# A change to a kernel

A Trainium2 kernel in raw Bass. Each change is traced through the code before it is run; then its result is given, and at the end why.

## The inputs

From the reference program:

~~~python
D_MODEL = 1024
BATCH = 1
SEQ = 256
DEPTH = 1
CHUNK = 64
EPS = 1e-6
NEG_BIG = -1e30
HG_HEADS = 8
HG_DK = 128
HG_DV = 128
HG_QK = HG_HEADS * HG_DK
HG_W = HG_HEADS * HG_DV
ML_HEADS = 4
ML_DQK = 128
ML_DV = 256
ML_CONV = 4
ML_QK = ML_HEADS * ML_DQK
ML_W = ML_HEADS * ML_DV
MB_HEADS = 16
MB_P = 64
MB_GROUPS = 4
MB_N = 128
MB_CONV = 4
MB_W = MB_HEADS * MB_P
MB_CONV_DIM = MB_W + 2 * MB_GROUPS * MB_N
D_FF = 2816
FFN_CONV = 3
N_BRANCH = 3
IN_SPLITS = (HG_QK, HG_QK, HG_W, HG_W,
             2 * ML_QK, ML_W, 2 * ML_HEADS, ML_W,
             MB_W, MB_CONV_DIM, MB_HEADS,
             N_BRANCH * D_MODEL)
N_IN = sum(IN_SPLITS)
DEPTH_2 = 2
GRID_W = 64
CTX_LEN = 256
A_WIDTH = D_MODEL // 4
A_GROUPS = 4
A_GDIM = A_WIDTH // A_GROUPS
CHUNK_2 = 128
B_HEAD_DIM = 64
B_HEADS = (D_MODEL // 2) // B_HEAD_DIM
B_KV_HEADS = B_HEADS // 4
B_WIDTH = B_HEADS * B_HEAD_DIM
WINDOW = 128
BLOCK = 128
C_V_DIM = 64
C_QK_DIM = C_V_DIM // 2
C_HEADS = (D_MODEL // 4) // C_V_DIM
def setup_inputs(seed=0):
    out = dict(first_inputs(seed))
    for name, value in second_inputs(seed + 1).items():
        if name != "x":
            out[name + "_2"] = value
    return out
def setup_inputs(seed=0):
    import zlib
    import numpy as np
    out = dict(_drawn_inputs(seed))
    spreads = {}
    factors = {'hg_norm_g': 3.815,
     'ml_conv_b': 8.0,
     'ml_norm_g': 4.073,
     'mb_conv_b': 4.33,
     'ffn_conv_b': 4.489,
     'b_ada_2': 4.096,
     'norm1_g_2': 8.0,
     'norm2_g_2': 8.0,
     'a_bs_2': 8.0,
     'b_qnorm_2': 8.0,
     'b_knorm_2': 8.0,
     'b_sink_2': 8.0,
     'c_qnorm_2': 8.0,
     'c_knorm_2': 8.0,
     'c_lam_2': 8.0,
     'c_subln_2': 64.0,
     'conv_b_2': 8.0}
    for name, (base, spread) in spreads.items():
        noise = np.random.default_rng([zlib.crc32(name.encode()), seed]).standard_normal(out[name].shape)
        drawn = base * np.exp(spread * noise) if base else spread * noise
        out[name] = jnp.asarray(drawn.astype(out[name].dtype))
    for name, factor in factors.items():
        out[name] = (out[name] * factor).astype(out[name].dtype)
    return out
~~~

## The kernel

This version passes the check below. Parts that the changes do not touch are left out, as marked.

~~~python
from contextlib import ExitStack, contextmanager
import numpy as np
import concourse.bass as bass
from concourse import mybir
F32 = mybir.dt.float32
F32R = mybir.dt.float32r
U8 = mybir.dt.uint8
ALU = mybir.AluOpType
ACT = mybir.ActivationFunctionType
AX = mybir.AxisListType
P = 128
D = 1024
DT = D // P
S = 256
# ... lines 15 to 23 left out
UNIT = 256
# ... lines 25 to 28 left out
LAYERS = 2
ARENA = 16896
HYBRID = 16640 + DT * 80
class Signal:
    def __init__(self, handle):
        self.handle, self.base, self.total = handle, 0, 0
    def one(self):
        self.total += 1
        return self.handle, 1
# ... lines 38 to 40 left out
    def at(self, n):
        return self.handle, self.base + n
# ... lines 43 to 51 left out
ROW_RIDES = {"out": (1, 2), "up0": (1, 3, 5, 6, 8, 10), "down0": (0, 1, 3, 4, 6), "up1": (0, 2, 4, 6, 8, 10), "down1": (0, 1, 3, 4, 5)}
assert sum(len(v) for v in ROW_RIDES.values()) == N_ADA * P // UNIT
class Core:
    def __init__(self, nc, ctx):
        self.nc, self.ctx, self.signals = nc, ctx, {}
        self.psum = ctx.enter_context(nc.psum_tensor("acc_psum", [P, 8, BANK], F32))
        self.ring = self.sbuf("ring", [P, RING, SLOT])
        self.loaded = [self.sig(f"weights_loaded_{i}") for i in range(RING)]
        self.high, self.low = (self.sbuf(n, [P, 2, SLOT], F32R) for n in ("w_high", "w_low"))
        self.high_ready = self.sig("weights_high_ready")
        self.low_ready = {e: self.sig(f"weights_low_ready_{e}") for e in ("pool", "dve")}
        self.stream = []
        self.released = self.sides = 0
        self.taken = 0
    def sbuf(self, name, shape, dt=F32):
        return self.ctx.enter_context(self.nc.sbuf_tensor(name + "_sb", shape, dt))
    def sig(self, name):
        if name not in self.signals:
            self.signals[name] = Signal(self.ctx.enter_context(self.nc.semaphore(name)))
        return self.signals[name]
# ... lines 72 to 81 left out
    def wait_loaded(self, eng, c):
        eng.wait_ge(self.loaded[c % RING].handle, 16 * (c // RING + 1))
    def place(self, g):
        split = [c for c, (_, y) in enumerate(self.stream) if y]
# ... lines 86 to 93 left out
    def split_high(self, act, g):
        c = self.place(g)
        if c is None:
            return
        self.wait_loaded(act, c)
        for piece in self.pieces(c):
            self.nc.scalar.activation(self.high[:, g % 2, piece], self.ring[:, c % RING, piece], ACT.Copy)\
                .then_inc(*self.high_ready.one())
    def split_low(self, eng, g, by):
# ... lines 103 to 105 left out
        for i, piece in enumerate(self.pieces(c)):
            eng.wait_ge(self.high_ready.handle, 2 * g + i + 1)
            eng.tensor_tensor(self.low[:, g % 2, piece], self.ring[:, c % RING, piece],
                              self.high[:, g % 2, piece].bitcast(F32), ALU.subtract).then_inc(*self.low_ready[self.stream[c][1]].one())
    def wait_parts(self, pe, g, k, kt):
        if k in (0, (kt + 1) // 2):
            handle, before = self.low_parts(self.place(g))
            pe.wait_ge(handle, before + (1 if k == 0 else 2))
    def release(self, sp, g, side=None):
        c1 = self.place(g)
        c1 = len(self.stream) - 1 if c1 is None else c1
        for c in range(self.released, c1 + 1):
            if self.stream[c][1]:
                handle, before = self.low_parts(c)
                sp.wait_ge(handle, before + 2)
            else:
                self.sides += 1
                sp.wait_ge(*side.multiplied.at(self.sides))
            self.load(sp, c + RING)
        self.released = c1 + 1
    def parts(self, g, kt, n):
        v = lambda t: t[:, g % 2, 0:kt * n].rearrange("p (k n) -> p k n", k=kt)
        return v(self.high), v(self.low)
def product(nc, out, stationary, moving, start, stop):
    (sh, sl), (mh, ml) = stationary, moving
    nc.tensor.matmul(out, sh, mh, start=start, stop=False)
    nc.tensor.matmul(out, sh, ml, start=False, stop=False)
    return nc.tensor.matmul(out, sl, mh, start=False, stop=stop)
# ... lines 134 to 140 left out
class Modulation:
    GROUPS = 4
    RESULTS = UNIT
    def __init__(self, core, cond, select, bias, result, sums):
        self.core, self.cond, self.select, self.bias, self.result, self.sums = core, cond, select, bias, result, sums
        self.taken = 0
        self.multiplied, self.copied, self.summed = (core.sig(n) for n in ("mod_multiplied", "mod_copied", "mod_summed"))
    def multiply(self, pe, n, c):
        core, slot = self.core, self.core.ring[:, c % RING, :].rearrange("p (k n) -> p k n", k=DT)
# ... lines 150 to 159 left out
    def copy(self, dve, n):
# ... lines 161 to 163 left out
        self.core.nc.vector.tensor_copy(self.sums[:, n % 2, :], self.core.psum[:, 7, 0:UNIT]).then_inc(*self.copied.one())
    def reduce(self, pe, n, m):
        core = self.core
# ... lines 167 to 176 left out
        ps = self.core.psum[:, 7, self.RESULTS + 2 * t0:self.RESULTS + 2 * t1].rearrange("p (t s) -> p t s", s=2)
        return nc.vector.tensor_tensor(self.result[:, t0:t1, :], ps, self.bias[:, t0:t1, :].broadcast_to([P, t1 - t0, 2]), ALU.add)
class RowModulation:
    def __init__(self, core, bias, result):
        self.core, self.bias, self.result = core, bias, result
        self.taken = 0
        self.multiplied, self.rows_ready, self.rows_in = (core.sig(n) for n in ("rows_multiplied", "cond_rows_ready", "cond_rows_loaded"))
    def dot(self, dve, n, c):
        core, slot = self.core, self.core.ring[:, c % RING, :].rearrange("p (j k) -> p j k", j=2)
# ... lines 186 to 188 left out
        else:
            dve.wait_ge(self.multiplied.handle, n)
# ... lines 191 to 196 left out
class Stream:
    def __init__(self, s, gain, shift, squares, weights=None, own=True):
        self.s, self.gain, self.shift, self.squares, self.weights, self.own = s, gain, shift, squares, weights, own
        self.cols = slice(s * S, (s + 1) * S)
# ... lines 201 to 204 left out
class TokenNorm:
    def __init__(self, core, name, X, H, streams, ident, bank):
        self.core, self.X, self.H, self.streams, self.ident, self.bank = core, X, H, streams, ident, bank
# ... lines 208 to 215 left out
        self.before = {id(x): x.total for x in [self.squared, self.summed, self.rooted, self.turned, self.spread_out, self.folded]
                       + self.valued + self.highed + self.lowed}
    def at(self, signal, n):
        return signal.handle, self.before[id(signal)] + n
    def square(self, act, p):
        for st in self.owners:
            self.core.nc.scalar.activation(st.pair(p), self.X[:, 2 * p:2 * p + 2, st.cols], ACT.Square).then_inc(*self.squared.one())
    def fold(self, dve, p):
        if not self.folds or p not in (1, 2):
            return
        dve.wait_ge(*self.at(self.squared, len(self.owners) * (p + 1)))
        if p == 2:
            dve.wait_ge(*self.at(self.folded, len(self.owners)))
        for st in self.owners:
            self.core.nc.vector.tensor_tensor(st.squares[:, 0, :], st.squares[:, 0, :], st.squares[:, p, :], ALU.add)\
                .then_inc(*self.folded.one())
    def sums(self, pe, p):
        core = self.core
# ... lines 234 to 245 left out
        core = self.core
# ... lines 247 to 256 left out
        core = self.core
# ... lines 258 to 262 left out
    def root(self, act, *biases):
        core, per = self.core, self.n // len(biases)
        act.wait_ge(*self.at(self.summed, 1))
        for i, bias in enumerate(biases):
            ins = core.nc.scalar.activation(self.tokens[:, i * per:(i + 1) * per], core.psum[:, self.bank, i * per:(i + 1) * per],
                                            ACT.Sqrt, scale=1.0 / D, bias=bias)
        ins.then_inc(*self.rooted.one())
    def reciprocal(self, dve):
        dve.wait_ge(*self.at(self.rooted, 1))
        self.core.nc.vector.reciprocal(self.tokens, self.tokens).then_inc(*self.turned.one())
    def spread(self, pe):
        core = self.core
        pe.wait_ge(*self.at(self.turned, 1))
        for c in range(self.n):
            mm = core.nc.tensor.matmul(core.psum[:, self.bank, c * P:(c + 1) * P], self.tokens[:, c:c + 1].broadcast_to([P, P]),
                                       self.ident, start=True, stop=True, skip_group_check=True)
        mm.then_inc(*self.spread_out.one())
    def spread_row(self, k):
        return self.core.psum[:, self.bank, k * S:(k + 1) * S]
    def value(self, dve, t, k=0):
        st = self.streams[k]
        if t == 0:
            dve.wait_ge(*self.at(self.spread_out, 1))
        self.core.nc.vector.scalar_tensor_tensor(st.v(t), self.X[:, t, st.cols], st.gain(t), self.spread_row(k), ALU.mult, ALU.mult)\
            .then_inc(*self.valued[k].one())
    def high(self, act, t, k=0):
        st = self.streams[k]
        act.wait_ge(*self.at(self.valued[k], t + 1))
        out = self.H[0][:, t, st.cols]
        if st.shift is None:
            ins = self.core.nc.scalar.activation(out, st.v(t), ACT.Copy)
        else:
            ins = self.core.nc.scalar.activation(out, st.v(t), ACT.Identity, bias=st.shift(t))
        ins.then_inc(*self.highed[k].one())
    def low(self, eng, t, k=0):
        st = self.streams[k]
        eng.wait_ge(*self.at(self.highed[k], t + 1))
        out, high = self.H[1][:, t, st.cols], self.H[0][:, t, st.cols].bitcast(F32)
        if st.shift is None:
            ins = eng.tensor_tensor(out, st.v(t), high, ALU.subtract)
        else:
            ins = eng.scalar_tensor_tensor(out, st.v(t), st.shift(t), high, ALU.add, ALU.subtract)
        ins.then_inc(*self.lowed[k].one())
    def parts(self, dve):
        for t in range(DT + 1):
            for k in range(len(self.streams)):
                if t < DT:
                    self.value(dve, t, k)
                if t >= 1:
                    self.low(dve, t - 1, k)
    def highs(self, act):
        for t in range(DT):
            for k in range(len(self.streams)):
                self.high(act, t, k)
# ... lines 317 to 322 stand in the diff
    def act(self, act, n):
        pass
    def dve(self, dve, link, n):
        pass
    def sp(self, sp, t):
        pass
class NormBehind(Hook):
    def __init__(self, norm, written, pairs):
        self.norm, self.written, self.pairs = norm, written, pairs
    def pe(self, pe, n):
        if n - 1 in self.pairs:
            self.norm.sums(pe, self.pairs[n - 1])
    def act(self, act, n):
        if n - 1 in self.pairs:
            p = self.pairs[n - 1]
            act.wait_ge(*self.written.at(2 * p + 2))
            self.norm.square(act, p)
# ... lines 340 to 342 left out
class ContextAhead(Hook):
    def __init__(self, norm, eps):
        self.norm, self.eps = norm, eps
    def pe(self, pe, n):
        if 2 <= n < 6:
            self.norm.sums(pe, n - 2)
        if n == 7:
            self.norm.spread(pe)
    def act(self, act, n):
        if n == 1:
            act.wait_ge(self.norm.core.sig("context_ready").handle, 16)
        if 1 <= n < 5:
            self.norm.square(act, n - 1)
        if n == 6:
            self.norm.root(act, self.eps)
        if 9 <= n < 13:
            for t in (2 * n - 18, 2 * n - 17):
                self.norm.high(act, t)
# ... lines 361 to 371 left out
class AttentionAhead(Hook):
    def __init__(self, core, i, adaM, pv, rows=None):
        self.core, self.i, self.adaM, self.pv, self.rows = core, i, adaM, pv, rows
        self.lam_init = 0.8 - 0.6 * float(np.exp(-0.3 * i))
        self.steps = core.sig("lambda_steps")
    def act(self, act, n):
        if n == 2:
            lamc = self.core.lam
            act.wait_ge(*self.steps.at(1))
            self.core.nc.scalar.activation(lamc[:, 0:2], lamc[:, 0:2], ACT.Exp).then_inc(*self.steps.one())
    def dve(self, dve, link, n):
        core, nc, pv, lamc, scratch = self.core, self.core.nc, self.pv, self.core.lam, self.core.lam[:, 4:]
# ... lines 384 to 389 left out
        if n == (1 if self.i == 0 else 6):
            gains = core.mod_gains
            if self.rows:
                dve.wait_ge(*self.rows.multiplied.at(len(ROW_RIDES["down1"])))
# ... lines 394 to 407 left out
class Store(Hook):
    def __init__(self, core, out, X, written):
        self.core, self.out, self.X, self.written, self.stored = core, out, X, written, core.sig("output_stored")
    def sp(self, sp, t):
        sp.wait_ge(*self.written.at(t + 1))
        sp.dma_start(self.out[t * P:(t + 1) * P, :], self.X[:, t, 0:S]).then_inc(*self.stored.dma())
class BranchNorm:
    def __init__(self, core, b, src, gain, gate, roots, per_root, Y):
        self.core, self.b, self.src, self.gain, self.gate, self.roots, self.per, self.Y = core, b, src, gain, gate, roots, per_root, Y
        self.root0 = (0, 4, 6)[b]
        self.squared, self.summed, self.rooted, self.valued, self.high, self.low = (core.sig("branch_" + n) for n in (
            "squared", "summed", "rooted", "valued", "high_ready", "low_ready"))
    def square(self, act, p):
        flat = self.src[:, 2 * p:2 * p + 2, :]
        out = self.core.norm_sq[:, p, :].rearrange("p (a b) -> p a b", a=2)
        self.core.nc.scalar.activation(out, flat, ACT.Square).then_inc(*self.squared.one())
    def sums(self, pe, p, bank):
        nc, psum, sq = self.core.nc, self.core.psum, self.core.norm_sq
        pe.wait_ge(*self.squared.at(4 * self.b + p + 1))
        if self.per == 1:
            mm = nc.tensor.matmul(psum[:, bank, :], self.core.ones[:, :], sq[:, p, :], start=True, stop=True)
        else:
            for i in range(2):
                mm = nc.tensor.matmul(psum[:, bank, p % 2 * S:(p % 2 + 1) * S], self.core.ones[:, :], sq[:, p, i * S:(i + 1) * S],
                                      start=(i == 0), stop=(i == 1), skip_group_check=True)
        mm.then_inc(*self.summed.one())
    def root(self, act, r, bank):
        act.wait_ge(*self.summed.at(4 * self.b + (r + 1) * self.per))
        self.core.nc.scalar.activation(self.roots[r], self.core.psum[:, bank, :], ACT.Sqrt, scale=1.0 / (P * self.per),
                                       bias=self.core.eps[:, 0:1]).then_inc(*self.rooted.one())
    def reciprocal(self, dve, link, r):
        dve.wait_ge(*self.rooted.at(self.root0 + r + 1))
        link(self.core.nc.vector.reciprocal(self.roots[r], self.roots[r]))
    def value(self, dve, link, p):
# ... lines 442 to 452 left out
    def part_high(self, act, p):
        act.wait_ge(*self.valued.at(4 * self.b + p + 1))
        self.core.nc.scalar.activation(self.Y[0][:, 2 * p:2 * p + 2, :], self.src[:, 2 * p:2 * p + 2, :], ACT.Copy)\
            .then_inc(*self.high.one())
    def part_low(self, dve, p):
        dve.wait_ge(*self.high.at(4 * self.b + p + 1))
        self.core.nc.vector.tensor_tensor(self.Y[1][:, 2 * p:2 * p + 2, :], self.src[:, 2 * p:2 * p + 2, :],
                                          self.Y[0][:, 2 * p:2 * p + 2, :].bitcast(F32), ALU.subtract).then_inc(*self.low.one())
def pack_columns(items):
    at, n = {}, 0
    for name, w in items:
        at[name] = (n, w)
# ... lines 465 to 478 left out
def build(nc, a, out):
    with ExitStack() as ctx:
        core = Core(nc, ctx)
        sb, sig = core.sbuf, core.sig
        par = sb("par", [P, PAR_N])
        con = sb("con", [P, CON_N])
        X = sb("X", [P, DT, 2 * S])
        H = tuple(sb(n, [P, DT, 2 * S], F32R) for n in ("h_high", "h_low"))
        core.ones = sb("ones", [P, P])
        core.eps = sb("eps", [P, 4 + LAYERS])
        core.norm_sq = sb("norm_sq", [P, 4, 512])
        core.norm_rt = sb("norm_rt", [P, 2048])
        core.norm_tokens = sb("norm_tokens", [P, 8])
        core.first_gain, core.first_weight = (sb(n, [P, DT])[:, :] for n in ("first_gain", "first_weight"))
# ... lines 493 to 497 left out
        core.gate_columns = sb("gate_columns", [P, ST, 3, MB_H])
        core.mod_gains = sb("mod_gains", [P, 2, DT, 2])
        core.lam = sb("lam", [P, 4 + 64])
# ... lines 501 to 512 left out
        ident = cn("ident")
# ... lines 514 to 520 left out
        def add(name, idx, low, first, rides=()):
# ... lines 522 to 546 left out
        with nc.Block() as core.block:
# ... lines 548 to 559 left out
            def _(dve):
                nc.vector.memset(core.ones[:, :], 1.0)
                spread = [(1 - 0.8 + 0.6 * float(np.exp(-0.3 * i))) ** -2 for i in range(LAYERS)]
# ... lines 563 to 566 left out
            def arena(name):
                with nc.sbuf_tensor(name, [P, HYBRID], F32) as core.arena:
# ... lines 569 to 572 left out
            norm2 = TokenNorm(core, "second", X, H, [Stream(0, lambda t: pr("norm2", t), None, core.norm_sq)], ident, 3)
            with arena("arena_hybrid"):
                hybrid_block(core, a, X, H, pr, pv, cn, con, view, ident, causal, small, mod, norm2)
            def norms_of(i):
                gains, rt = core.mod_gains, core.norm_rt[:, :].rearrange("p (a b) -> p a b", a=4)
                shift = lambda s_: lambda t: adaM[i][:, t, s_:s_ + 1]
                ctx = Stream(1, lambda t: gains[:, 0, t, 1:2], shift(1), core.norm_sq)
                if i == 0:
                    own = Stream(0, lambda t: core.first_gain[:, t:t + 1], shift(0), rt, core.first_weight)
                    return (TokenNorm(core, "stream", X, H, [own, Stream(0, None, None, rt, own=False)], ident, 6),
                            TokenNorm(core, "context", X, H, [ctx], ident, 7))
                return TokenNorm(core, "stream", X, H, [ctx, Stream(0, lambda t: gains[:, 0, t, 0:1], shift(0), rt)], ident, 6), None
            written = sig("proj_bank_free")
            xnorm, cnorm = norms_of(0)
            feed_forward(core, "1", X, H, S, norm2, lambda k, t: pr("ff_w", k * 44 + t), lambda t: pr("ff_b", t), 2,
                         lambda i, ps: nc.vector.tensor_tensor(X[:, i, 0:S], ps[:, 0:S], X[:, i, 0:S], ALU.add),
                         (4, 5, 6, 0, 1, 2, 7, 3), {}, sig("unit_done"), (2, 3, 4, 5, 0, 1),
                         [[NormBehind(xnorm, written, {4 * p + 3: p for p in range(4)}), ContextAhead(cnorm, core.eps[:, 0:1]),
                           AttentionAhead(core, 0, adaM[0], pv)]])
            for i in range(LAYERS):
# ... lines 593 to 600 stand in the diff
                        return ins
                    return f
                side = None if last else rows
                with arena(f"arena_attention{i}"):
                    joined = attention_layer(core, a, i, X, H, pr, pv, cn, view, ident, small, adaM[i], xnorm,
                                             [written.at(n) for n in (-3, -2)])
                with ExitStack() as held:
# ... lines 608 to 618 stand in the diff
                    else:
# ... lines 620 to 627 stand in the diff
def hybrid_block(core, a, X, H, pr, pv, cn, con, view, ident, causal, small, mod, norm2):
    nc, sig, psum = core.nc, core.sig, core.psum
    W8 = DT * S
    flat = lambda t: t.rearrange("p a b -> p (a b)")
    Y = tuple(p[:, :, S:2 * S] for p in H)
    spare = X[:, :, S:2 * S]
    q, k, f = view(0, HG_H, S), view(W8, HG_H, S), view(2 * W8, HG_H, S)
    v, g = view(3 * W8, ST, D), view(4 * W8, HG_H, S)
    attn = view(5 * W8, HG_H, 3 * P)
    o = spare
    lv, lv_in = view(8 * W8, 1, LEV_N // 4)[:, 0].bitcast(U8), view(6 * W8 + W8 // 2, 1, LEV_N)[:, 0]
    wg = view(HYBRID - DT * 80, DT, 80)
    vml, mq, go = view(7 * W8, ST, D), view(2 * W8, 2 * ML_H, S), view(5 * W8, DT, S)
# ... lines 641 to 645 left out
    cols = core.gate_columns
# ... lines 647 to 657 left out
    at = 0
# ... lines 659 to 699 left out
    def hg_scores(pe, i):
        n, h4 = i // GROUPS, i % GROUPS
        L, bank = levels[n], 3 + i % 4
# ... lines 703 to 718 left out
    def hg_queries(dve, n, h4):
        L = levels[n]
# ... lines 721 to 727 left out
        at, by = blocks(q, h4, half, 1), total(half, h4, 0)
# ... lines 729 to 736 left out
        at = blocks(k, h4, half, 0)
# ... lines 738 to 740 left out
        ps = psum[:, 3 + i % 4, :]
# ... lines 742 to 777 left out
    def gate_products(pe, half):
        if half == 0:
            pe.wait_ge(wg_ready.handle, 16)
# ... lines 781 to 887 left out
    tr, trr, cb, cbr = sig("mb_x_turned"), sig("mb_x_read"), sig("mb_cb_ready"), sig("mb_cb_read")
# ... lines 889 to 908 left out
    def mb_cb(pe):
# ... lines 910 to 917 left out
        mm.then_inc(*cb.one())
    def mb_keep_cb(dve):
        dve.wait_ge(*cb.at(1))
# ... lines 921 to 954 left out
    def mb_values(pe, j):
# ... lines 956 to 960 left out
        bank = 5 + j % 2
# ... lines 962 to 978 left out
    with core.phase() as block:
        @block.sync
        def _(sp):
# ... lines 982 to 987 left out
            for half in range(2):
                sp.wait_ge(x_ready[half].handle, 16)
            sp.wait_ge(par_ready.handle, 16)
            sp.wait_ge(*ml.low.at(8))
            sp.dma_start(X[:, :, S:2 * S], a["ctx"].rearrange("(k p) t -> p k t", p=P)).then_inc(*sig("context_ready").dma())
            sp.wait_ge(core.sig("constants_ready").handle, 16)
        @block.tensor
        def _(pe):
            def operand(name, u, kk):
                if u:
                    return
                if name == "q":
                    norm1.operand(pe, kk)
                if name in ("br_hg", "br_ml", "br_mb") and kk % 2 == 0:
                    b = ("br_hg", "br_ml", "br_mb").index(name)
                    pe.wait_ge(*hg.low.at(4 * b + kk // 2 + 1))
                if name == "out" and kk % 2 == 0:
                    pe.wait_ge(*mixed_low.at(kk // 2 + 1))
# ... lines 1006 to 1034 left out
            pe.wait_ge(identity.handle, 16)
            norm1.spread(pe)
            for n in range(UNITS):
                if n == 1:
                    pe.wait_ge(con_ready.handle, 16)
# ... lines 1040 to 1076 left out
        def _(act):
            def high(n):
                if n >= 2:
                    act.wait_ge(*done.at(n - 1))
                core.split_high(act, n)
# ... lines 1082 to 1129 left out
            for p in range(DT // 2):
                if p % 2 == 0:
                    act.wait_ge(x_ready[p // 2].handle, 16)
# ... lines 1133 to 1136 left out
            act.wait_ge(par_ready.handle, 16)
# ... lines 1138 to 1200 left out
        def _(dve):
            link = linker(dve, sig("dve_chain"))
            def low(n):
                core.split_low(dve, n, "dve")
# ... lines 1205 to 1222 left out
            def evict(n):
# ... lines 1224 to 1232 left out
                if name == "out":
                    nc.vector.tensor_tensor(X[:, here, 0:S], ps, X[:, here, 0:S], ALU.add).then_inc(*dve_read.one())
# ... lines 1235 to 1240 left out
                tmp = gated_tmp.rearrange("p (a b) -> p a b", a=2)
# ... lines 1242 to 1254 left out
            dve.wait_ge(par_ready.handle, 16)
            norm1.parts(dve)
            for n in range(UNITS + 1):
                if n == 1:
                    dve.wait_ge(con_ready.handle, 16)
                    nc.vector.tensor_reduce(mod.select, cn("ident").rearrange("p (g s) -> p s g", g=4)[:, 0:2, :], AX.X, ALU.add)
# ... lines 1261 to 1311 left out
                if n in (55, 58):
                    mb.reciprocal(dve, link, 0 if n == 55 else 1)
                    for p in (0, 1) if n == 55 else (2, 3):
                        mb.value(dve, link, p)
# ... lines 1316 to 1318 left out
                if START["out"] >= n > START["br_mb"]:
                    u = n - 1 - START["br_mb"]
                    dve.wait_ge(*mixed_high.at(u + 1))
                    nc.vector.tensor_tensor(H[1][:, 2 * u:2 * u + 2, 0:S], mixed[:, 2 * u:2 * u + 2, :],
                                            H[0][:, 2 * u:2 * u + 2, 0:S].bitcast(F32), ALU.subtract).then_inc(*mixed_low.one())
            norm2.reciprocal(dve)
    core.taken = UNITS
def out_projection(core, a, H, T, operand, order, banks, first_use, residual, norm, eps, side):
    nc, units = core.nc, 4
    acc, free = core.sig("proj_acc_ready"), core.sig("proj_bank_free")
    g0 = core.taken
    core.taken += units
    rides = ROW_RIDES["out"] if side else ()
# ... lines 1332 to 1338 stand in the diff
            if side:
                for handle, value in first_use[0]:
                    sp.wait_ge(handle, value)
                sp.dma_start(side.rows[:, :, :].rearrange("p a b -> p (a b)"), a["cond_rows"]).then_inc(*side.rows_in.dma())
# ... lines 1343 to 1349 stand in the diff
                    if i >= len(banks):
                        pe.wait_ge(*free.at(i - len(banks) + 1))
                    else:
                        for handle, value in first_use.get(banks[i], ()):
                            pe.wait_ge(handle, value)
                    for at, k in enumerate(order if i == 0 else range(DT)):
                        if j == 0:
                            core.wait_parts(pe, g0 + n, k, DT)
                        if i == 0:
                            operand(pe, k)
# ... lines 1360 to 1368 stand in the diff
                if n >= 1:
                    act.wait_ge(*acc.at(2 * n))
                core.split_high(act, g0 + n + 1)
# ... lines 1372 to 1380 stand in the diff
                core.split_low(pool, g0 + n + 1, "pool")
        @block.vector
# ... lines 1383 to 1396 stand in the diff
    with (nc.sbuf_tensor(f"u_high{tag}", [P, n, T], F32R) as uh, nc.sbuf_tensor(f"u_low{tag}", [P, n, T], F32R) as ul,
          nc.sbuf_tensor(f"u_filtered{tag}", [P, 4, T], F32) as tmp):
        def conv3(link, ch, o, ps):
            t = o.rearrange("p (s t) -> p s t", s=seg)
            pp = ps[:, 0:T].rearrange("p (s t) -> p s t", s=seg)
            for k in [k for k in range(3) if k != lead]:
                d = lead - k
                a, b = (t[:, :, d:S], pp[:, :, 0:S - d]) if d > 0 else (t[:, :, 0:S + d], pp[:, :, -d:S])
# ... lines 1405 to 1411 stand in the diff
            first_use = {b: [free.at(last[b] + 1 - tiles)] for b in up_banks}
            down(core, (uh, ul), T, seg == 1, down_banks, first_use, residual, hooks[p], side,
                 ROW_RIDES[f"down{p}"] if side else ())
            written = core.sig("proj_bank_free")
# ... lines 1416 to 1422 stand in the diff
        side.taken += len(rides)
    acc, free = core.sig("up_acc_ready"), core.sig("up_bank_free")
    tap, filt, sil, prod, hi, lo = (core.sig(n) for n in (
# ... lines 1426 to 1431 stand in the diff
        @block.sync
        def _(sp):
            core.release(sp, g0 + n_units, side)
        @block.tensor
        def _(pe):
# ... lines 1437 to 1442 stand in the diff
                    if k == 0 and i >= len(banks):
                        pe.wait_ge(*free.at(i - len(banks) + 1))
                    elif k == 0:
                        for handle, value in first_use.get(banks[i], ()):
                            pe.wait_ge(handle, value)
                    if j == 0:
                        core.wait_parts(pe, g0 + n, k, DT)
                        if together:
                            norm.operand(pe, k)
                    mm = product(nc, bank(i)[:, 0:T], [p[:, k, j * P:(j + 1) * P] for p in w],
                                 [p[:, k, 0:T] for p in H], k == 0, k == DT - 1)
                    if k == DT - 1:
                        mm.then_inc(*acc.one())
        @block.vector
        def _(dve):
            link = linker(dve, core.sig("dve_chain"))
            def multiply(n):
                dve.wait_ge(*sil.at(n + 1))
                g = tmp[:, 2 * (n % 2), :]
                link(nc.vector.tensor_tensor(g, g, tmp[:, 2 * (n % 2) + 1, :], ALU.mult))
                dve.sem_inc(*prod.one())
            def convolve(n, j):
                i = 2 * n + j
                dve.wait_ge(*tap.at(i + 1))
                conv3(link, first + n + FFT * j, tmp[:, 2 * (n % 2) + j, :], bank(i))
# ... lines 1468 to 1474 stand in the diff
                    convolve(n - 1, 1)
                if n < n_units:
                    core.split_low(dve, g0 + n + 1, "dve")
                if n:
                    multiply(n - 1)
                if n in rides:
                    side.dot(dve, m0 + rides.index(n), core.place(g0 + n) + 1)
                if n < n_units:
                    convolve(n, 0)
        @block.scalar
        def _(act):
            def first_tap(n, j):
                i = 2 * n + j
                w, b = lead_tap(first + n + FFT * j)
                act.wait_ge(*acc.at(i + 1))
                if n >= 2 and j == 0:
                    act.wait_ge(*lo.at(n - 1))
                elif j == 0 and lo.base:
# ... lines 1493 to 1506 stand in the diff
                    nc.scalar.activation(g, g, ACT.Silu).then_inc(*sil.one())
                if n < n_units:
                    first_tap(n, 0)
                if n:
                    act.wait_ge(*prod.at(n))
                    nc.scalar.activation(uh[:, n - 1, :], tmp[:, 2 * ((n - 1) % 2), :], ACT.Copy).then_inc(*hi.one())
        @block.gpsimd
        def _(pool):
            for n in range(n_units):
                pool.wait_ge(*hi.at(n + 1))
                nc.gpsimd.tensor_tensor(ul[:, n, :], tmp[:, 2 * (n % 2), :], uh[:, n, :].bitcast(F32), ALU.subtract)\
                    .then_inc(*lo.one())
def down(core, u, T, both, banks, first_use, residual, hooks, side, rides):
    nc, psum = core.nc, core.psum
    acc, free, past, lo = (core.sig(n) for n in ("proj_acc_ready", "proj_bank_free", "proj_first_half_done", "up_low_ready"))
    per = 2 if both else 1
    units = per * DT
    kept = per * FFH
    g0 = core.taken
# ... lines 1526 to 1530 left out
    def bank(t):
        return psum[:, banks[t % len(banks)], :]
    with core.phase() as block:
# ... lines 1534 to 1540 left out
        def _(pe):
            for n in range(units):
                t, h = n // per, n % per
                w = core.parts(g0 + n, FFH, P)
                if h == 0 and t >= len(banks):
                    pe.wait_ge(*free.at(t - len(banks) + 1))
                elif h == 0:
                    for handle, value in first_use.get(banks[t], ()):
                        pe.wait_ge(handle, value)
                for k in range(FFH):
                    core.wait_parts(pe, g0 + n, k, FFH)
# ... lines 1552 to 1555 left out
                mm.then_inc(*(acc if h == per - 1 else past).one())
# ... lines 1557 to 1561 left out
        def _(act):
            for n in range(units):
# ... lines 1564 to 1566 left out
                elif n:
                    act.wait_ge(*acc.at(t))
# ... lines 1569 to 1578 left out
        def _(dve):
            link = linker(dve, core.sig("dve_chain"))
            for n in range(units):
# ... lines 1582 to 1585 left out
                if h == per - 1:
                    dve.wait_ge(*acc.at(t + 1))
                    residual(t, bank(t)).then_inc(*free.one())
                for hook in hooks:
                    hook.dve(dve, link, n)
def attention_layer(core, a, i, X, H, pr, pv, cn, view, ident, small, adaM, norm, banks_read):
    nc, sig, psum = core.nc, core.sig, core.psum
    last = i == LAYERS - 1
    lam_init = 0.8 - 0.6 * float(np.exp(-0.3 * i))
    NT, NQ = 4, 2 if last else 4
    T = NQ * P
# ... lines 1597 to 1606 left out
    g0 = core.taken
    core.taken += len(ORDER)
    NC = 4 * NQ
    GAP = 3 if last else 2
    B0 = NC + GAP
    units = [("C", t, h) for t in range(NQ) for h in range(4)] + [None] * GAP + [("B", t, h) for t in range(NQ) for h in range(4)]
# ... lines 1613 to 1621 left out
    at = 0
# ... lines 1623 to 1635 left out
    cols = take(1, 512)[:, 0]
# ... lines 1637 to 1651 left out
    tmp, sq = r2[:, 0:1024], r2[:, 1024:2048].rearrange("p (a b) -> p a b", a=2)
# ... lines 1653 to 1694 left out
    with core.phase() as block:
        @block.sync
        def _(sp):
            sp.wait_ge(*sig("proj_acc_ready").at(0))
# ... lines 1699 to 1702 left out
        def _(pe):
            def scores(u):
                kind, t, h = units[u]
                k0, nk = keys(u)
                bank = 2 + 2 * (u % 2)
# ... lines 1708 to 1792 left out
            def side_use(n):
                what, j = SIDE[n]
                bank = n % 2
# ... lines 1796 to 1818 left out
            def between(s, q):
# ... lines 1820 to 1834 left out
            for s in range(NS):
# ... lines 1836 to 1845 left out
                for a_ in range(2 * DT):
                    k, e = (a_ // 2, a_ % 2) if by_part else (a_ % DT, a_ // DT)
                    t = 2 * half + e
                    if s == FIRST[g] and e == 0:
                        core.wait_parts(pe, g0 + g, k, DT)
                    if e == 0 and x_first:
                        pe.wait_ge(*norm.at(norm.lowed[1 if last else 0], k + 1))
# ... lines 1853 to 1866 left out
        def _(act):
# ... lines 1868 to 1896 left out
            def high(g):
                if g >= 2:
                    act.wait_ge(*done.at(LAST[g - 2] + 1))
                core.split_high(act, g0 + g)
            def turned_b(part):
                for n in part:
                    n_ = (NT if n == 0 else NQ) * P
                    act.wait_ge(*tu.at(4 + n + 1))
                    nc.scalar.activation(TT[:, TURNED[n], 0:n_], psum[:, 2 + n, 0:n_], ACT.Copy).then_inc(*tu_act.one())
# ... lines 1906 to 1918 left out
            def copy(u, second):
# ... lines 1920 to 1922 left out
                act.wait_ge(*tb.at(turns_before(u) + second + 1))
# ... lines 1924 to 1943 left out
            def side_read(n):
                what, j = SIDE[n]
                if what == "cat":
                    act.wait_ge(*su.at(n + 1))
                    nc.scalar.activation(H[0][:, j, 0:T], psum[:, n % 2, 0:T], ACT.Copy).then_inc(*cat_high.one())
# ... lines 1949 to 1960 left out
            for s in range(NS + 1):
                if s >= 1:
                    evict(s - 1)
                if s == slot_c + 3:
                    for j in (0, 2):
                        n_ = (NQ if j < 2 else NT) * P
# ... lines 1967 to 2000 left out
        def _(dve):
# ... lines 2002 to 2066 left out
            def maxima(u):
                kind, t, h = units[u]
                nk, bank = keys(u)[1], 2 + 2 * (u % 2)
# ... lines 2070 to 2151 left out
            def parts(k):
                for t in range(DT + 1):
                    if t < DT:
                        norm.value(dve, t, k)
                    if t >= 1:
                        norm.low(dve, t - 1, k)
# ... lines 2158 to 2167 left out
            for s in range(NS + 1):
# ... lines 2169 to 2171 left out
                if s == slot_c + 3:
                    for j in (1, 3):
                        n_ = (NQ if j < 2 else NT) * P
# ... lines 2175 to 2204 left out
    banks = (2, 3, 4, 5, 0, 1)
    reads = {b: [exr.at(0)] for b in (2, 3, 4, 5)} | {b: [su_read.at(0)] for b in (0, 1)}
    order = [j for what, j in SIDE if what == "cat"]
    def joined(pe, k):
# ... lines 2209 to 2238 left out
def units_of(w, cols=UNIT):
    w = np.asarray(w)
    w = w.reshape(-1, w.shape[-2], w.shape[-1])
    L, K, N = w.shape
# ... lines 2243 to 2308 left out
~~~

## The check

Each version is built for the chip and then run in the instruction-level simulator with its race detector on. The run must end, and the outputs must be finite and agree with the reference within bounds. A version can fail by a data race, a semaphore race, a deadlock, NaN or inf, wrong values, a read of memory that it has not written, or a refusal by the build. The simulator fills memory that was never written with NaN and refuses most reads of bytes that still belong to an earlier tile.

## Change 1, to the kernel above

~~~diff
--- before.py
+++ after.py
@@ -317,6 +317,29 @@
     def operand(self, pe, t):
         for k in range(len(self.streams)):
             pe.wait_ge(*self.at(self.lowed[k], t + 1))
+class TwoNorms:
+    def __init__(self, first, later, eps):
+        self.first, self.later, self.eps = first, later, eps
+    def parts(self, dve, residual):
+        first, later = self.first, self.later
+        first.value(dve, 0)
+        for t in range(1, DT + 1):
+            if t < DT:
+                first.value(dve, t)
+            first.low(dve, t - 1)
+            if t == 2:
+                residual(dve)
+        later.reciprocal(dve)
+        later.parts(dve)
+    def highs(self, act, residual_written, between):
+        for t in range(DT):
+            self.first.high(act, t)
+            if t == 1:
+                act.wait_ge(*residual_written)
+                self.later.square(act, DT // 2 - 1)
+        self.later.root(act, self.eps)
+        between()
+        self.later.highs(act)
 class Hook:
     def pe(self, pe, n):
         pass
@@ -593,8 +616,8 @@
                 last = i == LAYERS - 1
                 T = S if last else 2 * S
                 def residual(part):
-                    def f(n_, ps):
-                        for s_ in range(T // S):
+                    def f(n_, ps, only=None):
+                        for s_ in only or range(T // S):
                             ins = nc.vector.scalar_tensor_tensor(X[:, n_, s_ * S:(s_ + 1) * S], ps[:, s_ * S:(s_ + 1) * S],
                                                                  adaM[i][:, part * DT + n_, s_:s_ + 1], X[:, n_, s_ * S:(s_ + 1) * S],
                                                                  ALU.mult, ALU.add)
@@ -608,11 +631,15 @@
                     gains, rt = core.mod_gains, core.norm_rt[:, :].rearrange("p (a b) -> p a b", a=4)
                     streams = [Stream(s_, lambda t, s_=s_: gains[:, 1, t, s_:s_ + 1], lambda t, s_=s_: adaM[i][:, 3 * DT + t, s_:s_ + 1],
                                       (core.norm_sq, rt)[s_]) for s_ in range(T // S)]
-                    norm2 = TokenNorm(core, "second", X, H, streams, ident, 6)
+                    if last:
+                        norm2 = TokenNorm(core, "second", X, H, streams, ident, 6)
+                    else:
+                        norm2 = TwoNorms(TokenNorm(core, "second", X, H, streams[:1], ident, 6),
+                                         TokenNorm(core, "context", X, H, streams[1:], ident, 7), core.eps[:, 0:1])
                     if side:
                         rows.rows, rows.products = (held.enter_context(nc.sbuf_tensor(n, [P, 2, D], F32)) for n in (
                             "cond_rows", "mod_products"))
-                    out_projection(core, a, H, T, *joined, residual(2), norm2, core.eps[:, 0:1], side)
+                    rest = out_projection(core, a, H, T, *joined, residual(2), norm2, core.eps[:, 0:1], side)
                     if last:
                         store = Store(core, out, X, written)
                         hooks = [[store]]
@@ -620,8 +647,10 @@
                         xnorm, _ = norms_of(i + 1)
                         hooks = [[], [NormBehind(xnorm, written, {2 * p + 1: p for p in range(4)}), AttentionAhead(core, i + 1, adaM[i + 1], pv, rows)]]
                     feed_forward(core, f"2_{i}", X, H, T, norm2, lambda k, t: pr(f"cw{i}", k * 44 + t), lambda t: pr(f"cb{i}", t), 1, residual(5),
-                                 (2, 3, 4, 5, 0, 1, 7, 6), {b: [written.at(n)] for b, n in ((2, -1), (3, 0), (4, -5), (5, -4), (0, -3), (1, -2))},
-                                 sig("proj_acc_ready"), (2, 3, 4, 5, 0, 1), hooks, side)
+                                 (2, 3, 4, 5, 0, 1, 7, 6) if last else (4, 5, 0, 1, 2, 3, 7, 6),
+                                 {b: [written.at(n)] for b, n in (((2, -1), (3, 0), (4, -5), (5, -4), (0, -3), (1, -2)) if last else
+                                                                  ((4, -6), (5, -5), (0, -4), (1, -3), (2, 0), (3, 1)))},
+                                 sig("proj_acc_ready"), (2, 3, 4, 5, 0, 1), hooks, side, rest)
             @core.block.sync
             def _(sp):
                 sp.wait_ge(store.stored.handle, 16 * DT)
@@ -1332,7 +1361,10 @@
     if side:
         m0 = side.taken
         side.taken += len(rides)
-    behind = NormBehind(norm, free, {n: n for n in range(units)})
+    split = isinstance(norm, TwoNorms)
+    norms = (norm.first, norm.later) if split else (norm,)
+    whole = units - 1 if split else units
+    bank = lambda i: core.psum[:, banks[i % len(banks)], :]
     with core.phase() as block:
         @block.sync
         def _(sp):
@@ -1343,7 +1375,7 @@
             core.release(sp, g0 + units, side)
         @block.tensor
         def _(pe):
-            for n in range(units):
+            for n in range(whole):
                 w = core.parts(g0 + n, DT, UNIT)
                 for j in range(2):
                     i = 2 * n + j
@@ -1360,9 +1392,28 @@
                         mm = product(nc, core.psum[:, banks[i % len(banks)], 0:T], [p[:, k, j * P:(j + 1) * P] for p in w],
                                      [p[:, k, 0:T] for p in H], at == 0, at == DT - 1)
                     mm.then_inc(*acc.one())
-                behind.pe(pe, n)
-            behind.pe(pe, units)
-            norm.spread(pe)
+                if n >= 1 and not split:
+                    norm.sums(pe, n - 1)
+            if not split:
+                norm.sums(pe, units - 1)
+                norm.spread(pe)
+            else:
+                n, w = whole, core.parts(g0 + whole, DT, UNIT)
+                for s_ in range(2):
+                    for j in range(2):
+                        i = 2 * n + j
+                        if s_ == 0:
+                            pe.wait_ge(*free.at(i - len(banks) + 1))
+                        for k in range(DT):
+                            if s_ == 0 and j == 0:
+                                core.wait_parts(pe, g0 + n, k, DT)
+                            if s_ and j and k == DT // 2:
+                                norm.first.spread(pe)
+                            mm = product(nc, bank(i)[:, s_ * S:(s_ + 1) * S], [p[:, k, j * P:(j + 1) * P] for p in w],
+                                         [p[:, k, s_ * S:(s_ + 1) * S] for p in H], k == 0, k == DT - 1)
+                        mm.then_inc(*acc.one())
+                        if s_ and j == 0:
+                            norm.first.sums(pe, units - 1)
         @block.scalar
         def _(act):
             for n in range(units):
@@ -1372,9 +1423,13 @@
                 if side and n == 0:
                     act.wait_ge(side.rows_in.handle, 16)
                     core.nc.scalar.activation(side.rows[:, :, :], side.rows[:, :, :], ACT.Silu).then_inc(*side.rows_ready.one())
-                behind.act(act, n)
-            behind.act(act, units)
-            norm.root(act, eps)
+                if n >= 1:
+                    act.wait_ge(*free.at(2 * n))
+                    for each in norms:
+                        each.square(act, n - 1)
+            act.wait_ge(*free.at(2 * units))
+            norms[0].square(act, units - 1)
+            norms[0].root(act, eps)
         @block.gpsimd
         def _(pool):
             for n in range(units):
@@ -1383,14 +1438,22 @@
         def _(dve):
             for n in range(units):
                 core.split_low(dve, g0 + n + 1, "dve")
-                behind.norm.fold(dve, n - 1)
+                for each in norms:
+                    each.fold(dve, n - 1)
                 if n in rides:
                     side.dot(dve, m0 + rides.index(n), core.place(g0 + n) + 1)
                 for i in (2 * n, 2 * n + 1):
                     dve.wait_ge(*acc.at(i + 1))
-                    residual(i, core.psum[:, banks[i % len(banks)], :]).then_inc(*free.one())
-            norm.reciprocal(dve)
-def feed_forward(core, tag, X, H, T, norm, cw, cb, lead, residual, up_banks, first_use, done_before, down_banks, hooks, side=None):
+                    residual(i, bank(i), (0,) if n == whole else None).then_inc(*free.one())
+            if split:
+                dve.wait_ge(*acc.at(2 * units + 1))
+                residual(2 * units - 2, bank(2 * units - 2), (1,)).then_inc(*free.one())
+            norms[0].reciprocal(dve)
+    def last_residual(dve):
+        dve.wait_ge(*acc.at(0))
+        residual(2 * units - 1, bank(2 * units - 1), (1,)).then_inc(*free.one())
+    return last_residual, free
+def feed_forward(core, tag, X, H, T, norm, cw, cb, lead, residual, up_banks, first_use, done_before, down_banks, hooks, side=None, rest=None):
     nc = core.nc
     seg = T // S
     n = FFT if seg == 1 else FFH
@@ -1405,7 +1468,7 @@
                 link(nc.vector.scalar_tensor_tensor(a, b, cw(k, ch), a, ALU.mult, ALU.add))
         for p, first in enumerate(range(0, FFT, n)):
             up(core, H, T, first, n, lambda ch: (cw(lead, ch), cb(ch)), conv3, tmp, uh, ul, None if p else norm,
-               up_banks, first_use, done_before, side, ROW_RIDES[f"up{p}"] if side else ())
+               up_banks, first_use, done_before, side, ROW_RIDES[f"up{p}"] if side else (), rest)
             free = core.sig("up_bank_free")
             tiles = 2 * n
             last = {b: max(i for i in range(tiles) if up_banks[i % len(up_banks)] == b) for b in up_banks}
@@ -1416,7 +1479,7 @@
             lastd = {b: max(i for i in range(DT) if down_banks[i % len(down_banks)] == b) for b in down_banks}
             first_use = {b: [written.at(lastd[b] + 1 - DT)] for b in down_banks}
             done_before = core.sig("proj_acc_ready")
-def up(core, H, T, first, n_units, lead_tap, conv3, tmp, uh, ul, norm, banks, first_use, done_before, side=None, rides=()):
+def up(core, H, T, first, n_units, lead_tap, conv3, tmp, uh, ul, norm, banks, first_use, done_before, side=None, rides=(), rest=None):
     nc, psum = core.nc, core.psum
     if side:
         m0 = side.taken
@@ -1426,6 +1489,7 @@
         "up_first_tap", "up_filtered", "up_silu_ready", "up_product_ready", "up_high_ready", "up_low_ready"))
     g0 = core.taken
     core.taken += n_units
+    split = isinstance(norm, TwoNorms)
     def bank(i):
         return psum[:, banks[i % len(banks)], :]
     with core.phase() as block:
@@ -1437,6 +1501,26 @@
             for n in range(n_units):
                 w = core.parts(g0 + n, DT, UNIT)
                 together = norm is not None and n == 0
+                if together and split:
+                    for j in range(2):
+                        for handle, value in first_use.get(banks[j], ()):
+                            pe.wait_ge(handle, value)
+                    for s_, each in enumerate((norm.first, norm.later)):
+                        cols = slice(s_ * S, (s_ + 1) * S)
+                        for k in range(DT):
+                            if s_ == 0:
+                                core.wait_parts(pe, g0, k, DT)
+                            each.operand(pe, k)
+                            for j in range(2):
+                                mm = product(nc, bank(j)[:, cols], [p[:, k, j * P:(j + 1) * P] for p in w],
+                                             [p[:, k, cols] for p in H], k == 0, k == DT - 1)
+                                if s_ and k == DT - 1:
+                                    mm.then_inc(*acc.one())
+                            if s_ == 0 and k == 4:
+                                norm.later.sums(pe, DT // 2 - 1)
+                            if s_ == 0 and k == 6:
+                                norm.later.spread(pe)
+                    continue
                 for a_ in range(2 * DT):
                     k, j = (a_ // 2, a_ % 2) if together else (a_ % DT, a_ // DT)
                     i = 2 * n + j
@@ -1468,7 +1552,9 @@
                 dve.sem_inc(*free.one())
                 if j == 0:
                     dve.sem_inc(*filt.one())
-            if norm:
+            if norm and split:
+                norm.parts(dve, rest[0])
+            elif norm:
                 norm.parts(dve)
             for n in range(n_units + 1):
                 if n:
@@ -1493,14 +1579,20 @@
                     act.wait_ge(*lo.at(0))
                 nc.scalar.activation(tmp[:, 2 * (n % 2) + j, :], bank(i)[:, 0:T], ACT.Identity, bias=b, scale=w)\
                     .then_inc(*tap.one())
-            act.wait_ge(*done_before.at(0))
+            def first_weights():
+                act.wait_ge(*done_before.at(0))
+                core.split_high(act, g0 + 1)
+            if norm and split:
+                norm.highs(act, rest[1].at(1), first_weights)
+            else:
+                first_weights()
+                if norm:
+                    norm.highs(act)
             for n in range(n_units + 1):
                 if n:
                     first_tap(n - 1, 1)
-                if n < n_units:
+                if 0 < n < n_units:
                     core.split_high(act, g0 + n + 1)
-                if n == 0 and norm:
-                    norm.highs(act)
                 if n:
                     g = tmp[:, 2 * ((n - 1) % 2), :]
                     act.wait_ge(*filt.at(n))
~~~

### Trace

1. The diff, hunk by hunk.
 - `TwoNorms` holds `first` and `later` and gives `parts` (DVE) and `highs` (ACT).
 - `residual(part)` gains `only`.
 - Layer 0 gets `first` ("second", bank 6, norm_sq) and `later` ("context", bank 7, norm_rt). `out_projection` returns `rest`.
 - `feed_forward` gets new up banks (4,5,0,1,2,3,7,6), with waits -6,-5,-4,-3,0,1.
 - `out_projection` takes `whole` = 3. Unit 3 runs as column halves s_=0,1, each with j=0,1. `sums`, `spread`, `square`, `fold` and the residual order change, and the last residual half moves to the next phase.
 - `up` runs its unit 0 by halves, with `later.sums` and `later.spread` inside. The ACT order changes through `first_weights`.

2. Counts of `acc` (proj_acc_ready). Units 0 to 2 give 1..6. Unit 3 gives s0j0=7, s0j1=8, s1j0=9, s1j1=10. DVE waits `acc.at(i + 1)`: 7 for tile 6 and 8 for tile 7, both with `(0,)`. It then waits `acc.at(2 * units + 1)` = 9 for tile 6 `(1,)`. `last_residual` waits `acc.at(0)` in the next phase, which is 10 if a phase advances the base at its end. The body of `phase` is left out, but `written.at(-1)` and similar uses outside phases rest on that. The counts agree.

3. Counts of `free`. Tiles 0..5 give 1..6 on banks 2,3,4,5,0,1. Tile 6 s0 gives 7, tile 7 s0 gives 8, tile 6 s1 gives 9, and tile 7 s1 gives 10 in the up phase. With base 9, bank 4 is 3 = -6, bank 5 is -5, bank 0 is -4, bank 1 is -3, bank 2 is 9 = 0 and bank 3 is 10 = 1. Every entry of the new table matches. `rest[1].at(1)` is 10, the last residual.

4. Does unit 3 deadlock? After s1j0, PE runs `norm.first.sums(pe, units - 1)`, which needs `first.square(3)`. ACT issues that after `free.at(8)`, and DVE reaches 8 after acc 8. PE has already given 8. `first.spread` at s1, j=1, k=4 needs the reciprocal. DVE issues it after residual 6 `(1,)`, which waits for acc 9, attached to s1j0 before the sums. ACT's root needs only `summed`. There is no cycle.

5. Does up deadlock? `later.sums` at k=4 needs `later.square(3)`. ACT issues it after high(1) and free 10. DVE gives free 10 at t=2 after `first.low(1)`, which needs high(1). ACT's `later.root` follows high(7) and needs PE's sums at k=4, which need lowed 5 and `later.square(3)`. `later.spread` at k=6 needs `later.reciprocal`, which follows first.low(7) and the root. `between()` waits for acc 10, long given. The chain closes.

6. ACT formerly waited for `done_before.at(0)` before writing H; now `first.high` comes first. Can it overwrite H under PE? `first.high` waits for `valued`, whose first value waits for `spread_out`. That spread sits at s1j1 k=4, after every s_=0 matmul. The TensorE page says MATMULs start and complete in program order, so no reader of columns 0:256 remains. `later.highs` writes columns 256:512 after `between()` has waited for acc 10. The H question closes on those two waits.

7. Weight buffers. `core.split_high(act, g0 + 1)` reuses the parity of out unit 3 and follows acc 10. The loop condition `0 < n < n_units` drops the n=0 split that `first_weights` issues, so each split occurs once, also for non-split norms. In up p=1, `norm` is None, so `split` is False and `rest` is unused.

8. Banks 6 and 7. `later.sums` first writes bank 7 behind squared, free 10 and acc 10. Old ACT and DVE readers sit earlier in queues whose later work this wait covers. Up tiles 6 and 7 write banks 7 and 6 only after unit 0, whose s_=1 operands wait for `lowed` of all later parts, hence for every value read. Tokens are rewritten by `later.root` after `summed`, which PE posts after `first.spread`. The body of `sums` and how `folds` is set are left out, so whether p=3 alone covers all pairs cannot be read. The unconditional fold calls fit that design but do not prove it.

9. PSUM groups. In up, banks 4 and 5 each hold one closed half before the s_=1 half starts, and the sums go to bank 7. In out_projection, tile 6 s0 stops before tile 6 s1 starts in bank 2. A new start clears bits, not data (the Trainium skill's PSUM page), so the finished half keeps its values.

10. Who orders readers against the second half's writes? Bank 3 first. DVE reads tile 7 s0 (columns 0:256), raising free to 8. PE writes bank 3 columns 256:512 at s1j1, after `first.sums` waited for `squared`, which ACT posted after free 8. That pair is ordered.

11. Bank 2 is different. DVE `residual(6, bank(6), (0,))` reads columns 0:256 after acc 7. PE runs s0j1 in bank 3, with `if s_ == 0: pe.wait_ge(*free.at(i - len(banks) + 1))` waiting only for free 2. It then starts s1j0 in bank 2 columns 256:512. With s_=1 the `free` wait is skipped, `wait_parts` is skipped, and the sums wait comes after s1j0. No wait in PE covers free 7 before this write. The bytes are disjoint, but bank and partitions are the same. The PSUM page states that a TensorE write and a VectorE read of one bank and quadrant collide even on disjoint columns, and asks for a semaphore guard by bank.

12. Is the distance an order? PE spends 24 matmuls of 256 columns on s0j1 while DVE reads 256 columns, so by time the read normally ends first. DVE may be late after `split_low` and `fold`, and nothing forces the margin. Issue distance is not a semaphore, so the pair is unordered on the printed code.

13. Engine legality. The residual reads one PSUM tensor with an SBUF scalar and X, as before. `only or range(...)` takes `(0,)` as true, so half selection works. The last residual writes X tile 7 columns 256:512 before `later.square(3)` reads them, through free 10.

14. Weighing. Counts, H reuse and the cross-phase residual hold. The one open pair is tile 6: the DVE read of bank 2 against the PE write of s1j0, a bank conflict with no ordering wait. A detector that compares bytes or simulated times would let it through, leaving a real chance of passing. The forecast is a data race at that bank.

Verdict before the run: it fails with a data race (chance of passing: 45 in 100).

### Result

The version failed with a data race.

~~~text
PsumBankConflict: PSUM bank conflict (core 0): DVE READ(acc_psum) and the earlier PE WRITE(acc_psum) both use PSUM bank 2, partitions 0-31, and nothing orders them: the earlier instruction is PE instruction #6839 and engine DVE is only synchronized with PE instructions through #6814.
Prior Instruction I-12014 :  PE Matmult out=[dt.float32@acc_psum_set+1280:[[4096, 128], [1, 256]]] in=[dt.float32r@h_high_sb_set+256:[[4096, 128], [1, 256]], dt.float32r@w_high_sb_set+2048:[[4096, 128], [1, 128]]] start_tensor_calc=True stop_tensor_calc=False tile_size=(128, 128) tile_position=(0, 0) 
Current Instruction I-12168 : DVE TensorScalarPtr wait:S[proj_acc_ready]>=15 out=[dt.float32@X_sb_set+3072:[[4096, 128], [1, 256]]] in=[dt.float32@acc_psum_set+1024:[[4096, 128], [1, 256]], dt.float32@modulation0_sb_set+44:[[96, 128], [1, 1]], dt.float32@X_sb_set+3072:[[4096, 128], [1, 256]]] op0=AluOpType.mult reverse0=False op1=AluOpType.add reverse1=False apply_transpose=False is_tensor_scalar_addr=False is_scalar_tensor_tensor=True is_tensor_tensor_scan=False negate_second_output=False  update:S[proj_bank_free]++1
~~~

## Trying a fix

Step 11 found this fault. PE #6814 ends s0j0 (acc 7, the `>=15` in the DVE wait), 24 matmuls of s0j1 follow, and #6839 opens s1j0 in bank 2. The repair tried here holds that write for free 7. Waiting by tile also states bank 3's order directly.

~~~diff
--- before.py
+++ after.py
@@ -1403,6 +1403,5 @@
                     for j in range(2):
                         i = 2 * n + j
-                        if s_ == 0:
-                            pe.wait_ge(*free.at(i - len(banks) + 1))
+                        pe.wait_ge(*free.at(i + 1 if s_ else i - len(banks) + 1))
                         for k in range(DT):
                             if s_ == 0 and j == 0:
~~~

PE now waits for free 7 before s1j0 and free 8 before s1j1, so each first-half read ends before its bank is written again. DVE gives those counts after acc 7 and 8, both already issued by PE, so no cycle forms, and no count changes. The remaining risk is a hidden second fault in the left-out bodies of `sums` and `TokenNorm`, or in the reordered norms of `up`, which the first run may not have reached. Chance of passing: 79 in 100.

The patched version passed the check.

The run confirms that PE's waits for `free` 7 and 8 let the version pass with no deadlock; the patched version was not run on a chip. It cures the fault: s1j0 can no longer overlap DVE's first-half read of bank 2, which is the overlap given up. The wait for 8 repeats an order that bank 3 already had by step 10; no run tested either wait alone.

## Why change 1 failed

The rule is in the message and the Trainium skill's PSUM page: two engines in one bank and quadrant need ordering even for disjoint columns. The page reports error 1004 and wrong reads when they overlap, so a run on the chip could go wrong; this overlap was not run there. Before the change PE wrote tile 6 whole before DVE read it, and `free` guarded bank reuse.

The trace in hindsight. Step 11 decided it, and steps 2, 3 and 10 hold with it. Step 12's timing, "the read normally ends first", was a guess; the message lists the PE write as the earlier access. Steps 4, 5, 8 and 10 rested on the left-out `sums` body, step 2 on left-out `phase`. The result settles step 14's doubt about the detector: disjoint columns of one bank count. The first run left the fold question of step 8 unsettled; the patched version keeps those lines and passed.

To carry over. When a matmul tile is split into column halves that are evacuated separately, check that PE's second-half write and the other engine's read of the first half are ordered, one way or the other, by bank and quadrant and not by columns, or that the second half goes to another released bank.
